# A change to a kernel

A Trainium2 kernel in raw Bass. Each change is traced through the code before it is run; then its result is given, and at the end why.

## The inputs

From the reference program:

~~~python
D_MODEL = 1024
BATCH = 1
SEQ = 1024
DEPTH = 2
DEC_BATCH = 1
DEC_SEQ = 32
PAST_LEN = 128
CHUNK = 64
N_META = 16
HEAD_DIM = 64
N_HEADS = 8
N_KV_HEADS = 2
N_GROUPS = N_HEADS // N_KV_HEADS
IDX_HEADS = 4
IDX_DIM = 64
ROT_DIM = HEAD_DIM // 4
ROPE_THETA = 500000.0
CONV_DIM = D_MODEL // 2
CONV_WIDTH = 3
D_FF = 4 * D_MODEL
TOPK_MAX = 256
Q_BLOCK = 128
EPS = 1e-6
Q_COLS = N_HEADS * HEAD_DIM
KV_COLS = N_KV_HEADS * HEAD_DIM
END_Q = Q_COLS
END_K = END_Q + KV_COLS
END_V = END_K + KV_COLS
END_IQ = END_V + IDX_HEADS * IDX_DIM
END_IK = END_IQ + IDX_DIM
END_IW = END_IK + IDX_HEADS
END_CB = END_IW + CONV_DIM
END_CC = END_CB + CONV_DIM
END_CX = END_CC + CONV_DIM
END_GA = END_CX + D_MODEL
D_IN = END_GA + D_MODEL
kernel_name = "hybrid_dsa_shortconv_stream_step"
_drawn_inputs = setup_inputs
def setup_inputs(seed: int = 0) -> dict:
    key = jax.random.key(seed)
    ks = jax.random.split(key, 16)
    f32 = jnp.float32
    def nrm(k, shape, scale):
        return jax.random.normal(k, shape, f32) * scale
    return {
        "x_prompt": nrm(ks[0], (BATCH, SEQ, D_MODEL), 1.0),
        "x_sample": nrm(ks[1], (DEC_BATCH, DEC_SEQ, D_MODEL), 1.0),
        "cache_k": nrm(ks[2], (DEPTH, DEC_BATCH, PAST_LEN, N_KV_HEADS, HEAD_DIM), 1.0),
        "cache_v": nrm(ks[3], (DEPTH, DEC_BATCH, PAST_LEN, N_KV_HEADS, HEAD_DIM), 1.0),
        "cache_kidx": nrm(ks[4], (DEPTH, DEC_BATCH, PAST_LEN, IDX_DIM), 1.0),
        "state_conv": nrm(ks[5], (DEPTH, DEC_BATCH, CONV_WIDTH - 1, CONV_DIM), 1.0),
        "meta_tokens": nrm(ks[6], (N_META, D_MODEL), 1.0),
        "norm_gains": 1.0 + nrm(ks[7], (DEPTH, 4, D_MODEL), 0.05),
        "w_in": nrm(ks[8], (DEPTH, D_MODEL, D_IN), D_MODEL ** -0.5),
        "conv_w": nrm(ks[9], (DEPTH, CONV_WIDTH, CONV_DIM), CONV_WIDTH ** -0.5),
        "w_attn_out": nrm(ks[10], (DEPTH, Q_COLS, D_MODEL), Q_COLS ** -0.5),
        "w_conv_out": nrm(ks[11], (DEPTH, CONV_DIM, D_MODEL), CONV_DIM ** -0.5),
        "w_o": nrm(ks[12], (DEPTH, D_MODEL, D_MODEL), D_MODEL ** -0.5),
        "w_up": nrm(ks[13], (DEPTH, D_MODEL, D_FF), D_MODEL ** -0.5),
        "w_down": nrm(ks[14], (DEPTH, D_FF, D_MODEL), D_FF ** -0.5),
    }
def setup_inputs(seed=0):
    import zlib
    import numpy as np
    out = dict(_drawn_inputs(seed))
    spreads = {}
    factors = {}
    for name, (base, spread) in spreads.items():
        noise = np.random.default_rng([zlib.crc32(name.encode()), seed]).standard_normal(out[name].shape)
        drawn = base * np.exp(spread * noise) if base else spread * noise
        out[name] = __import__('jax').numpy.asarray(drawn.astype(out[name].dtype))
    for name, factor in factors.items():
        out[name] = (out[name] * factor).astype(out[name].dtype)
    return out
~~~

## The kernel

This version passes the check below. Parts that the changes do not touch are left out, as marked.

~~~python
import numpy as np
import concourse.bass as bass
from concourse import mybir
from contextlib import ExitStack
F32, F32R, U32, BF16 = mybir.dt.float32, mybir.dt.float32r, mybir.dt.uint32, mybir.dt.bfloat16
I32 = mybir.dt.int32
ALU, ACT, AX = mybir.AluOpType, mybir.ActivationFunctionType, mybir.AxisListType
P = 128
D_MODEL, SEQ, DEPTH, DEC_SEQ, PAST = 1024, 1024, 2, 32, 128
CHUNK, N_META, HD, NH, NKV, NIDX, ROT = 64, 16, 64, 8, 2, 4, 16
CONV, D_FF, TOPK_P, TOPK_S, EPS = 512, 4096, 256, 40, 1e-6
GROUP = NH // NKV
KT = D_MODEL // P
META0, NEW0 = SEQ, SEQ + N_META
NTOK = SEQ + N_META + DEC_SEQ
T, NCH = 1074, 3
CW = T // NCH
PAST0, NKEY = NTOK, NTOK + PAST
SPECIAL = SEQ // P
MS = N_META + DEC_SEQ
ORDER = [SPECIAL] + list(range(SPECIAL))
ROWS = [P] * SPECIAL + [MS]
C_IK, C_K, C_V, C_IW = 768, 832, 960, 1088
QC, QG = 1092, 364
# ... lines 25 to 33 left out
EXT = [N_META + P * (i + 1) for i in range(SPECIAL)] + [MS + PAST]
RANKED = [SPECIAL] + list(range(1, SPECIAL))
SC_OFF, MB_OFF = {}, {}
# ... lines 37 to 40 left out
SC_COLS = _o
_o = 0
for _t in ORDER:
    MB_OFF[_t] = _o
    _o += EXT[_t]
MB_COLS = _o
BIG = 1e30
BITS = 31
def pieces(t):
    if t == SPECIAL:
        return [(0, META0, EXT[t])]
    out, c = [(0, META0, N_META)], N_META
    while c < EXT[t]:
        n = min(512 - c % 512, EXT[t] - c)
        out.append((c, c - N_META, n))
        c += n
    return out
def key_tiles(t):
# ... lines 59 to 64 stand in the diff
    ctx = ExitStack()
    with ctx:
        names = set()
        def sem(name):
            assert name not in names
            names.add(name)
            return ctx.enter_context(nc.semaphore(name))
# ... lines 72 to 82 left out
        def at(name, shape, dt, offset):
            return nc.alloc_sbuf_tensor_at(name, shape, dt, offset=offset)
        def own(name, shape, dt):
            return at(name, shape, dt, region(size(shape, dt)))
        ROW = (T * 4 + 31) // 32 * 32
        r_x = region(KT * T * 4 + 160)
        r_a = region(2 * KT * QC * 4)
        r_h = region(2 * KT * T * 4)
        r_q = region(10 * 256 * 4 + 2 * NKEY * 4)
        r_w = region(4 * 1024 * 4)
        X = at("X", [P, KT, T], F32, r_x)
        SC = at("SC", [P, SC_COLS], F32, r_x)
        MB = at("MB", [P, MB_COLS], BF16, r_x + SC_COLS * 4)
# ... lines 96 to 108 left out
        GS = at("GS", [P, 2, T], F32, r_a + KT * T * 4 + ROW)
        H = at("H", [P, 2, KT, T], F32R, r_h)
        HN = at("HN", [P, KT, T], F32, r_h + KT * T * 4)
# ... lines 112 to 121 stand in the diff
        SS = at("SS", [P, T], F32, r_q + 2 * ROW)
        RS = at("RS", [P, T], F32, r_q + 3 * ROW)
        W = at("W", [P, 2, 2, KT, P], F32R, r_w)
        ST = at("ST", [P, NBLK, P], F32R, r_w)
        R0 = at("R0", [P, EXT[7]], F32, r_w + NBLK * P * 4)
        KH = at("KH", [P, 4, P], F32R, r_w + NBLK * P * 4 + 4160)
        assert NBLK * P * 4 + 4160 + 2048 <= 16384 and EXT[7] * 4 <= 4160
        r_m = r_x + SC_COLS * 4
        R1 = at("R1", [P, EXT[7]], F32, r_m)
        QH = at("QH", [P, NH, P], F32R, r_m + 4160)
        PR = at("PR", [P, 3, PAST], F32, r_m + 4160 + 4096)
        assert 4160 + 4096 + 3 * PAST * 4 <= MB_COLS * 2
# ... lines 134 to 139 stand in the diff
        IQ = own("IQ", [P, 4, P], F32R)
        RT = own("RT", [P, 2, NROT, ROT], F32)
        WI = own("WI", [P, 2, NIDX], F32)
        CST = own("CST", [P, sum(CONST_COLS.values())], F32)
        cst, _c = {}, 0
        for k, n in CONST_COLS.items():
            cst[k] = CST[:, _c:_c + n]
# ... lines 147 to 162 stand in the diff
            return PS[:, b:b + n, 0:CW]
        def ch(ap):
            return ap.rearrange("p (c n) -> p c n", c=NCH)
        flat = PS[:, :, :].rearrange("p b n -> p (b n)")
        inputs_in = sem("inputs_in")
        x_in = [sem("x_in%d" % i) for i in range(4)]
        consts_ready = sem("consts_ready")
# ... lines 170 to 193 left out
        topk_step = sem("topk_step")
        gates_drained, gates_stored = sem("gates_drained"), [sem("gates_stored0"), sem("gates_stored1")]
        cc_drained, conv_drained, conv_step = sem("cc_drained"), sem("conv_drained"), sem("conv_step")
# ... lines 197 to 205 stand in the diff
        half_done = sem("half_done")
        half_drained, merge_step, merge_drained, m_hi, m_lo = (
            sem("half_drained"), sem("merge_step"), sem("merge_drained"), sem("m_hi"), sem("m_lo"))
        wo_drained = sem("wo_drained")
        up_scaled = sem("up_scaled")
# ... lines 211 to 225 stand in the diff
        def _(sp):
            sp.dma_start(CST[:, :], d["consts"]).then_inc(inputs_in, 16)
            with sp.Fori(0, DEPTH) as l:
                for k in range(KT):
                    sp.wait_ge(raw_split, l * NRAW + k + 1)
                    sp.dma_start(RAW[:, k % 2, :], d["w_qkv"][bass.ds(l * KT + k, 1), :, :]
                                 .rearrange("a p c -> p (a c)")).then_inc(raw_in[k % 2], 16)
                with sp.Fori(0, NSLAB // 2) as g:
                    for s in range(2):
                        sp.wait_ge(raw_split, l * NRAW + KT + g * 2 + s + 1)
                        sp.dma_start(RAW[:, s, 0:KT * P],
                                     d["w_slab"][bass.ds(l * NSLAB + g * 2 + s, 1), :, :]
                                     .rearrange("a p c -> p (a c)")).then_inc(raw_in[s], 16)
            sp.wait_ge(y_out, KT * 16)
            sp.wait_ge(conv_out, (DEPTH + 1) * 16)
            sp.wait_ge(cache_out, DEPTH * 9 * 16)
            sp.wait_ge(x_stored, 2 * DEPTH * KT * 16)
            sp.wait_ge(gates_stored[0], DEPTH * 8 * 16 + 16)
            sp.wait_ge(gates_stored[1], DEPTH * 8 * 16 + 16)
            sp.wait_ge(qs_stored, DEPTH * 9 * 16)
            sp.wait_ge(ks_stored, DEPTH * 9 * 16)
            sp.wait_ge(past_stored, DEPTH * 16)
        @block.gpsimd
        def _(g_):
            g_.memset(ones[:], 1.0).then_inc(ones_made, 1)
            g_.wait_ge(ones_made, 1)
            g_.sem_inc(raw_split, 2)
            def split(hi, lo, raw, count):
                one = ones[:, 0:1].broadcast_to(list(raw.shape))
                g_.tensor_tensor(hi, raw, one, ALU.mult).then_inc(hi_split, 1)
                g_.wait_ge(hi_split, count)
                g_.tensor_tensor(lo, raw, hi.bitcast(F32), ALU.subtract).then_inc(raw_split, 1)
            def add_squares(n):
                for j in range(KT - 1):
                    g_.wait_ge(sq_made, n * KT + j + 1)
                    if j:
                        g_.wait_ge(sq_added, n * KT + j)
                    g_.tensor_tensor(SS[:, :], SQ[:, j % 2, :], SS[:, :] if j else
                                     ones[:, 0:1].broadcast_to([P, T]), ALU.add if j else ALU.mult)\
                      .then_inc(sq_added, 1)
            with g_.Fori(0, DEPTH) as l:
                g_.wait_ge(down_drained, l * 32 + 2)
                for k in range(KT):
                    if k == 2:
                        add_squares(l * 4)
                    if k == 6:
                        g_.wait_ge(rs_bcast, l * 4 + 1)
                    g_.wait_ge(raw_in[k % 2], (l * (NRAW // 2) + k // 2 + 1) * 16)
                    split(WQ[:, 0, k, :], WQ[:, 1, k, :], RAW[:, k % 2, :], l * NRAW + k + 1)
                for s in range(2):
                    g_.wait_ge(turned, (l + 1) * 27)
                    if s == 1:
                        g_.wait_ge(idx_added, (l + 1) * 32)
                        g_.wait_ge(ks_stored, (l + 1) * 9 * 16)
                    g_.wait_ge(raw_in[s], (l * (NRAW // 2) + KT // 2 + 1) * 16)
# ... lines 281 to 283 left out
                def split_slabs(g0, g1):
                    with g_.Fori(g0, g1) as g:
                        for s in range(2):
                            g_.wait_ge(raw_in[s], (l * (NRAW // 2) + KT // 2 + g + 1) * 16)
                            g_.wait_ge(slab_done, l * NSLAB + g * 2 + s - 1)
# ... lines 289 to 295 left out
        def _(pe):
            def slab(l, i, s, b0, act, ks=range(KT), signal=True):
                ks = list(ks)
                for k in ks:
                    last = slab_step(s, b0, act, k, k == ks[0], k == ks[-1])
                last.then_inc(slab_done if signal else half_done, 1)
# ... lines 302 to 308 left out
            def first_slabs(act, ready, drained):
                for s in range(2):
                    drained(s)
                    for k in range(KT):
                        if s == 0:
                            ready(k)
                        last = slab_step(s, 3 * s, act, k, k == 0, k == KT - 1)
                    last.then_inc(slab_done, 1)
            def slab_in(l, i):
                pe.wait_ge(raw_split, l * NRAW + KT + i + 3)
            def sums(n):
                pe.wait_ge(sq_added, (n + 1) * KT)
                for t in range(9):
                    m = ROWS[t] if t < 8 else T - SEQ
                    last = nc.tensor.matmul(PS[0:m, 6, t:t + 1], SS[:, t * P:t * P + m], ones[:, 0:1],
                                            start=True, stop=True)
                last.then_inc(sums_done, 1)
            def broadcast(n, b0=0):
                for t in range(9):
                    pe.wait_ge(rs_done, n * 9 + t + 1)
                    m = ROWS[t] if t < 8 else T - SEQ
                    o = b0 * 512 + t * P if t < 8 or b0 == 0 else CW
                    last = nc.tensor.matmul(flat[:, o:o + m], ones[0:m, :], DN[0:m, t, 0:m],
                                            start=True, stop=True)
                last.then_inc(rs_bcast, 1)
# ... lines 334 to 340 stand in the diff
                pe.wait_ge(rs_copied, (l * 4 + 1) * 2)
                def proj(n, ks=range(KT)):
                    if n >= 9:
                        return
                    t = ORDER[n]
                    m = ROWS[t]
                    if n and 0 in ks:
                        pe.wait_ge(sb_copied, l * 9 + n)
                    for k in ks:
# ... lines 350 to 353 left out
                        for a, w in ((0, 0), (0, 1), (1, 0)):
                            for b in range(3):
                                last = nc.tensor.matmul(PS[0:m, b, 0:QG], H[:, a, k, t * P:t * P + m],
# ... lines 357 to 359 left out
                    if KT - 1 in ks:
                        last.then_inc(proj_done, 1)
                def turn(n, blocks, b0, evacs):
# ... lines 363 to 365 left out
                    for i, blk in enumerate(blocks):
                        o = (b0 + i // 4) * 512 + (i % 4) * P
                        last = nc.tensor.matmul(flat[:, o:o + m], ST[0:m, blk, :], identr[0:m, 0:m],
                                                start=True, stop=True)
                    last.then_inc(turned, 1)
                def scores(n, h):
# ... lines 372 to 380 left out
                    for dst, key, w in pieces(t):
                        for x in range(2):
                            last = nc.tensor.matmul(flat[0:m, 2560 + dst:2560 + dst + w],
# ... lines 384 to 408 left out
                for j in range(4):
                    for w in range(3):
                        i = 3 * j + w
                        if i == 0:
                            for k in range(4, KT):
                                last = slab_step(0, 0, H, k, False, k == KT - 1)
                            last.then_inc(slab_done, 1)
# ... lines 416 to 433 left out
                pe.wait_ge(gates_drained, (l + 1) * NGATE + 2)
                pe.wait_ge(v_put, (l + 1) * 9)
                pe.wait_ge(v_ones, l + 1)
# ... lines 437 to 481 stand in the diff
                    m = ROWS[t]
# ... lines 483 to 508 stand in the diff
                        pe.wait_ge(o_hi, (l + 1) * 18)
                        pe.wait_ge(o_lo, (l + 1) * 18)
                        pe.wait_ge(half_drained, l * NMERGE + g * 2 + s + 1)
# ... lines 512 to 531 left out
                for s in range(2):
                    slab_in(l, S_MLP + s)
                    for k in range(KT):
# ... lines 535 to 539 left out
                        last = slab_step(s, 3 * s, H, k, k == 0, k == KT - 1)
                    last.then_inc(slab_done, 1)
# ... lines 542 to 573 left out
        def _(act):
            def copy(out, in_):
                return nc.scalar.activation(out, in_, ACT.Copy)
            def square(n, j):
                if j >= 2:
                    act.wait_ge(sq_added, n * KT + j - 1)
                nc.scalar.activation(SQ[:, j % 2, :], X[:, j, :], ACT.Square).then_inc(sq_made, 1)
            def std(n, b0=0):
                nc.scalar.activation(SQRT[:, :], cst["ident"][:, 0:1], ACT.Sqrt).then_inc(act_self, 1)
                act.wait_ge(sums_done, n + 1)
                nc.scalar.activation(MEAN[:, 0, 0:8], PS[:, 6, 0:8], ACT.Copy,
                                     scale=1.0 / D_MODEL, bias=EPS).then_inc(act_self, 1)
                nc.scalar.activation(MEAN[0:T - SEQ, 0, 8:9], PS[0:T - SEQ, 6, 8:9], ACT.Copy,
                                     scale=1.0 / D_MODEL, bias=EPS).then_inc(act_self, 1)
# ... lines 588 to 590 left out
                copy(RS[:, 0:SEQ], flat[:, b0 * 512:b0 * 512 + SEQ]).then_inc(rs_copied, 1)
                o = CW if b0 else SEQ
                copy(RS[:, SEQ:T], flat[:, o:o + T - SEQ]).then_inc(rs_copied, 1)
            def split_h(l):
                for j in range(KT):
                    act.wait_ge(norm_used, l * 3 * KT + j + 1)
                    copy(H[:, 0, j, :], HN[:, j, :]).then_inc(h_hi, 1)
            def residual_load(l, w):
                act.wait_ge(slab_done, l * NSLAB + (S_MLP + (NFB * 16 - 8) * w))
                act.wait_ge(x_stored, (l * 2 + w + 1) * KT * 16)
                for half in range(2):
                    act.dma_start(XT[:, half * 4:half * 4 + 4, :], d["x_keep"][:, half * 4:half * 4 + 4, :])\
                       .then_inc(xt_in[half], 16)
            def keep(j):
                act.dma_start(d["x_keep"][:, j, :], X[:, j, :]).then_inc(x_stored, 16)
            for i in range(4):
# ... lines 607 to 614 stand in the diff
                act.sem_inc(s_, 16)
            act.sem_inc(x_new, KT)
            with act.Fori(0, DEPTH) as l:
                for j in range(KT):
                    act.wait_ge(x_in[j // 2], 16)
                    act.wait_ge(x_new, l * 2 * KT + j + 1)
                    square(l * 4, j)
                for j in range(KT):
                    keep(j)
                std(l * 4)
                act.wait_ge(rs_bcast, l * 4 + 1)
                act.dma_start(V[:, 9, :, 0:HD], d["past_v"][bass.ds(l, 1)].rearrange("a p x n -> p (a x) n"))\
# ... lines 627 to 632 left out
                copy(IK[:, 0, PAST0:NKEY], PR[:, 0, :]).then_inc(past_hi, 1)
                copy(KH[:, 0:4:2, :], PR[:, 1:3, :]).then_inc(past_hi, 1)
                def relu_scores(n, h):
# ... lines 636 to 642 left out
                    dst = (R0, R1)[h % 2]
# ... lines 644 to 714 left out
                def conv_hi_copy(j):
                    act.wait_ge(conv_drained, l * 8 + 2 * j + 2)
                    copy(A[:, 0, 4 + j, :], CB[:, :]).then_inc(conv_hi, 1)
                for j in range(4):
# ... lines 719 to 721 left out
                    copy(ch(CC[:, :]), bank(3 * (3 * j % 2))).then_inc(cc_drained, 1)
# ... lines 723 to 741 left out
                def q_load(a):
                    m = ROWS[ORDER[a]]
                    act.dma_start(QS[:, a % 3, :, 0:m].bitcast(F32), d["qs_keep"][ORDER[a], :, :, 0:m])\
                        .then_inc(qs_in[a % 3], 16)
                for i, cols in enumerate((slice(META0, NKEY), slice(0, META0))):
                    act.dma_start(KS[:, :, cols].bitcast(F32), d["ks_keep"][:, :, cols]).then_inc(ks_in[i], 16)
                    q_load(i)
                q_load(2)
                def o_hi_copy(i):
                    a, kv = divmod(i, NKV)
# ... lines 752 to 768 stand in the diff
                while i < 18:
                    o_hi_copy(i)
                    i += 1
# ... lines 772 to 784 left out
                act.wait_ge(pv_done, (l + 1) * NU)
# ... lines 786 to 791 left out
                for s in range(2):
                    n = l * NMERGE + NMERGE - 2 + s
                    act.wait_ge(merge_step, n + 1)
                    copy(H[:, 0, NMERGE - 2 + s, :], MM[:, s, :]).then_inc(m_hi, 1)
# ... lines 796 to 804 left out
                for j in range(KT):
                    act.wait_ge(x_new, (l * 2 + 1) * KT + j + 1)
                    nc.scalar.activation(H[:, 0, j, :], X[:, j, :], ACT.Copy,
                                         scale=cst["gain"][:, bass.ds(l * 32 + 16 + j, 1)]).then_inc(h_hi, 1)
# ... lines 809 to 831 left out
        def _(dve):
# ... lines 833 to 843 left out
            def inv_rms(n):
                v, s, r = (MEAN[:, i, :] for i in range(3))
                dve.wait_ge(std_done, n + 1)
                V_.reciprocal(r, s).then_inc(rs_step, 1)
                dve.wait_ge(rs_step, n * 4 + 1)
                V_.tensor_tensor(r, v, r, ALU.mult).then_inc(rs_step, 1)
                dve.wait_ge(rs_step, n * 4 + 2)
                V_.tensor_tensor(s, s, r, ALU.add).then_inc(rs_step, 1)
                dve.wait_ge(rs_step, n * 4 + 3)
                V_.reciprocal(r, s).then_inc(rs_step, 1)
                dve.wait_ge(rs_step, n * 4 + 4)
                for t in range(9):
                    m = ROWS[t] if t < 8 else T - SEQ
                    V_.tensor_scalar(DN[0:m, t, 0:m], cst["ident"][0:m, 0:m], MEAN[0:m, 2, t:t + 1], 2.0,
                                     ALU.mult, ALU.mult).then_inc(rs_done, 1)
            def scale_row(l, w, j):
                V_.scalar_tensor_tensor(X[:, j, :] if w % 2 else HN[:, j, :], X[:, j, :], cst["gain"][:, bass.ds(l * 32 + w * 8 + j, 1)],
                                        RS[:, :], ALU.mult, ALU.mult).then_inc(norm_used, 1)
# ... lines 862 to 871 left out
            def lo_row(l, j):
                dve.wait_ge(x_new, (l * 2 + 1) * KT + j + 1)
                dve.wait_ge(h_hi, (l * 2 + 1) * KT + j + 1)
                V_.scalar_tensor_tensor(H[:, 1, j, :], X[:, j, :], cst["gain"][:, bass.ds(l * 32 + 16 + j, 1)],
                                        H[:, 0, j, :].bitcast(F32), ALU.mult, ALU.subtract).then_inc(h2_lo, 1)
            def residual(l, w):
                n = l * 4 + 2 * w + 1
                dve.wait_ge(rs_copied, (n + 1) * 2)
                for j in range(KT):
                    scale_row(l, 2 * w + 1, j)
                    dve.wait_ge(norm_used, (l * 3 + 1 + w) * KT + j + 1)
                    dve.wait_ge(xt_in[j // 4], (l * 2 + w + 1) * 16)
                    V_.tensor_tensor(X[:, j, :], X[:, j, :], XT[:, j, :], ALU.add).then_inc(x_new, 1)
                    if w == 0 and j:
# ... lines 886 to 892 stand in the diff
                dve.sem_inc(s_, 2)
            for s_ in (merge_drained, half_drained):
                dve.sem_inc(s_, 1)
            dve.wait_ge(inputs_in, 16)
            with dve.Fori(0, DEPTH) as l:
                add_square(l * 4, KT - 1)
                inv_rms(l * 4)
                dve.wait_ge(rs_bcast, l * 4 + 1)
                V_.memset(V[:, :, :, HD:P], 1.0).then_inc(v_ones, 1)
                normed_split(l, 0, l * 2)
                dve.wait_ge(past_hi, (l + 1) * 2)
                V_.tensor_tensor(IK[:, 1, PAST0:NKEY], PR[:, 0, :], IK[:, 0, PAST0:NKEY].bitcast(F32),
# ... lines 905 to 907 left out
                def rotate(n):
# ... lines 909 to 916 left out
                    V_.tensor_tensor(RT[0:m, 0, :, :], heads[:, :, 0:ROT], cos, ALU.mult).then_inc(rope_step, 1)
                    V_.tensor_tensor(RT[0:m, 1, :, 0:hr], heads[:, :, hr:ROT], sin[:, :, 0:hr],
                                     ALU.mult).then_inc(rope_step, 1)
                    V_.tensor_tensor(RT[0:m, 1, :, hr:ROT], heads[:, :, 0:hr], sin[:, :, hr:ROT],
                                     ALU.mult).then_inc(rope_step, 1)
# ... lines 922 to 925 left out
                    V_.tensor_tensor(heads[:, :, 0:ROT], RT[0:m, 0, :, :], RT[0:m, 1, :, :],
                                     ALU.add).then_inc(roped, 1)
                def lo_parts(n):
# ... lines 929 to 933 left out
                    V_.tensor_tensor(ST[0:m, 0:12, HD:P], SB[0:m, 0:C_IK].rearrange("p (h c) -> p h c", c=HD),
                                     ST[0:m, 0:12, 0:HD].bitcast(F32), ALU.subtract).then_inc(st_lo, 1)
                    for half in range(2):
                        V_.tensor_tensor(ST[0:m, 13:18:2, half * HD:(half + 1) * HD],
                                         SB[0:m, C_IK:C_V].rearrange("p (h c) -> p h c", c=HD),
                                         ST[0:m, 12:18:2, 0:HD].bitcast(F32), ALU.subtract).then_inc(st_lo, 1)
                def add_scores(n, h):
# ... lines 941 to 944 left out
                    row = SC[0:m, SC_OFF[t]:SC_OFF[t] + EXT[t]]
# ... lines 946 to 966 left out
                def by_segment(pick, b0):
                    for c, nb, lo, hi, col in segs:
                        n = nb * (hi - lo)
                        o, x = (ap.rearrange("p (c n) -> p c n", c=nb) for ap in pick(c * CW + lo, col, n))
                        last = V_.tensor_tensor(o, PS[:, b0 + c:b0 + c + nb, lo:hi], x, ALU.mult)
# ... lines 972 to 1006 left out
                def did(ins):
                    ins.then_inc(topk_step, 1)
                    k_[0] += 1
                def settled():
                    dve.wait_ge(topk_step, l * N_TOPK + k_[0])
                def row(t):
# ... lines 1013 to 1032 left out
                for b in range(BITS - 1, -1, -1):
# ... lines 1034 to 1042 left out
                    if b < BITS - 1 and step == 0 and 1 <= j <= 4:
                        conv_lo_part(j - 1)
                    if b < BITS - 1 and step < 2 and j < 4:
                        (conv_input, conv_gate)[step](j)
                    settled()
                did(V_.tensor_tensor(TC[:], TU[:], TX[:], ALU.bitwise_xor))
                settled()
                dve.wait_ge(cache_out, (l + 1) * 9 * 16)
# ... lines 1051 to 1057 stand in the diff
                    kth = TC[0:m, c:c + 1].bitcast(F32)
                    did(V_.tensor_scalar(mask, row(t), kth, cst["negk"][0:m, c:c + 1], ALU.is_gt, ALU.add,
                                         accum_out=CNT[0:m, c:c + 1]))
                    did(V_.tensor_scalar(eq, row(t), kth, None, ALU.is_equal))
                    settled()
                    did(V_.tensor_scalar(NEED[0:m, c:c + 1], CNT[0:m, c:c + 1], -1.0, None, ALU.mult))
                    if t == SPECIAL:
                        did(V_.tensor_tensor_scan(rank[:, MS:e], eq[:, MS:e], eq[:, MS:e], 0.0,
                                                  ALU.add, ALU.max))
                        settled()
                        did(V_.tensor_tensor_scan(rank[:, 0:MS], eq[:, 0:MS], eq[:, 0:MS], rank[:, e - 1:e],
                                                  ALU.add, ALU.max))
                    else:
                        did(V_.tensor_tensor_scan(rank, eq, eq, 0.0, ALU.add, ALU.max))
                    settled()
                    did(V_.scalar_tensor_tensor(eq, rank, NEED[0:m, c:c + 1], eq, ALU.is_le, ALU.mult))
# ... lines 1074 to 1118 stand in the diff
                    dve.wait_ge(o_hi, l * 18 + i + 1)
# ... lines 1120 to 1142 stand in the diff
                        n = l * NMERGE + g * 2 + s
                        dve.wait_ge(half_done, n + 1)
                        dve.wait_ge(gate_in[s], (l * 4 + g + 1) * 32)
                        V_.tensor_tensor(ch(MBB[:, :]), bank(3), ch(GB[:, s, :]), ALU.mult)\
                            .then_inc(merge_drained, 1)
                        dve.wait_ge(slab_done, l * NSLAB + S_MERGE + g * 2 + s + 1)
                        V_.tensor_tensor(ch(MA[:, :]), bank(0), ch(GA[:, s, :]), ALU.mult)\
# ... lines 1150 to 1152 left out
                        V_.tensor_tensor(MM[:, s, :], MA[:, :], MBB[:, :], ALU.add).then_inc(merge_step, 1)
# ... lines 1154 to 1167 left out
                V_.memset(X[:, :, :], 0.0).then_inc(acc_zero, 1)
                def up(b):
                    with dve.Fori(0, 4) as g:
                        for s in range(2):
# ... lines 1172 to 1175 left out
                            V_.tensor_tensor(SQ[:, s, :], SQ[:, s, :], RS[:, :], ALU.mult).then_inc(up_scaled, 1)
                            dve.wait_ge(up_scaled, i + 1)
                            V_.tensor_tensor(SQ[:, s, :], SQ[:, s, :], SQ[:, s, :], ALU.mult).then_inc(up_sq, 1)
# ... lines 1179 to 1183 left out
                def down(b, j, s):
                    row_ = X[:, bass.ds(j, 1), :].rearrange("p a (c n) -> p (a c) n", c=NCH)
# ... lines 1186 to 1234 left out
        both = _slab(np.concatenate([w_attn_out[l], w_conv_out[l]], 0))
# ... lines 1236 to 1254 left out
    for k, shape in OUTS.items():
# ... lines 1256 to 1276 left out
~~~

## The check

Each version is built for the chip and then run in the instruction-level simulator with its race detector on. The run must end, and the outputs must be finite and agree with the reference within bounds. A version can fail by a data race, a semaphore race, a deadlock, NaN or inf, wrong values, a read of memory that it has not written, or a refusal by the build. The simulator fills memory that was never written with NaN and refuses most reads of bytes that still belong to an earlier tile.

## Change 1, to the kernel above

~~~diff
--- before.py
+++ after.py
@@ -59,6 +59,13 @@
     if t == SPECIAL:
         return [(0, META0, MS, SPECIAL), (MS, PAST0, PAST, SPECIAL + 1)]
     return [(N_META + P * j, P * j, P, j) for j in range(t + 1)] + [(0, META0, N_META, SPECIAL)]
+def row_pieces(t):
+    return pieces(t) if EXT[t] <= 1024 else [(0, 0, 512), (512, 512, 512)]
+NGRP = 9 * NKV
+ROW_UNITS = [(i, g) for i in range(NGRP) for g in range(0 if EXT[ORDER[i // NKV]] <= 1024 else -1, GROUP)]
+ROW_NO = {u: k for k, u in enumerate(ROW_UNITS)}
+NROW = len(ROW_UNITS)
+LONG = max(EXT)
 CONST_COLS = {"gain": DEPTH * 4 * KT, "convw": DEPTH * 3 * 4, "state": DEPTH * 4 * 2,
               "rcos": 9 * ROT, "rsin": 9 * ROT, "negk": 8, "posk": 8, "adm": EXT[SPECIAL], "ident": P}
 def build(nc, d):
@@ -112,10 +119,12 @@
         KS = at("KS", [P, 4, NKEY], F32R, r_h)
         r_k = r_h + 16 * NKEY
         QS = at("QS", [P, 3, NH, P], F32R, r_k)
-        DG = at("DG", [P, 2, GROUP, P], F32R, r_k + 12288)
-        PT = at("PT", [P, 3, 512], F32, r_k + 12288 + 4096)
-        RD = at("RD", [HD, 512], F32, r_k + 12288 + 4096 + 6144)
-        O2 = at("O2", [P, 2, 2, P], F32, r_k + 12288 + 4096 + 6144 + 2048)
+        PA = at("PA", [P, 2 * GROUP, LONG], F32, r_k + 12288)
+        PB = at("PB", [P, GROUP, LONG], F32, r_x)
+        O2 = at("O2", [P, 2, 2, P], F32, r_k + 12288 + 2 * GROUP * LONG * 4)
+        assert 16 * NKEY + 12288 + 2 * GROUP * LONG * 4 + 2048 <= 2 * KT * T * 4 and GROUP * LONG <= SC_COLS
+        def prob(i, g):
+            return PA[:, i % 3 * GROUP + g, :] if i % 3 < 2 else PB[:, g, :]
         V = at("V", [P, 10, NKV, P], F32, r_q)
         IK = at("IK", [P, 2, NKEY], F32R, r_q + 10 * 256 * 4)
         SQ = at("SQ", [P, 2, T], F32, r_q)
@@ -134,6 +143,7 @@
         PASS = at("PASS", [P, SC_COLS], BF16, r_q + 10 * 256 * 4)
         assert SC_COLS * 2 <= 2 * NKEY * 4
         RANK = at("RANK", [P, EXT[7]], F32, r_q + 10 * 256 * 4)
+        PT = at("PT", [P, 3, 512], F32, r_q + 10 * 256 * 4)
         XT = at("XT", [P, KT, T], F32, r_h)
         DN = at("DN", [P, 9, P], F32, r_a + 2 * KT * QC * 4 - 9 * P * 4)
         RAW = own("RAW", [P, 2, QC], F32)
@@ -147,16 +157,17 @@
             _c += n
         SQRT = own("SQRT", [P, 1], F32)
         identr = own("identr", [P, P], F32R)
-        bigI = own("bigI", [P, GROUP, P], BF16)
         ones = own("ones", [P, P], F32)
-        onesr = own("onesr", [P, P], F32R)
         MEAN = own("MEAN", [P, 3, 9], F32)
         TU = own("TU", [P, 8], U32)
         TX = own("TX", [P, 8], U32)
         TC = own("TC", [P, 8], U32)
         CNT = own("CNT", [P, 8], F32)
         NEED = own("NEED", [P, 8], F32)
-        MX = own("MX", [P, 2, NH], F32)
+        LEAST = own("LEAST", [P, 3 * GROUP], F32)
+        TAIL = own("TAIL", [P, GROUP], F32)
+        DEN = own("DEN", [P, 3 * GROUP], F32)
+        RDEN = own("RDEN", [P, 3 * GROUP], F32)
         CO = own("CO", [P, 4, 4], F32)
         PS = ctx.enter_context(nc.psum_tensor("PS", [P, 8, 512], F32))
         def bank(b, n=3):
@@ -197,9 +208,10 @@
         conv_hi, conv_lo, conv_out = sem("conv_hi"), sem("conv_lo"), sem("conv_out")
         conv_tap = sem("conv_tap")
         qs_in, ks_in = [sem("qs_in0"), sem("qs_in1"), sem("qs_in2")], [sem("ks_in0"), sem("ks_in1")]
-        logit_done, max_done, diag_made = sem("logit_done"), sem("max_done"), sem("diag_made")
-        lt_done, pt_made, pv_done = sem("lt_done"), sem("pt_made"), sem("pv_done")
-        rden_made, o_made, o_hi, o_lo = sem("rden_made"), sem("o_made"), sem("o_hi"), sem("o_lo")
+        logit_done, masked, tail_masked = sem("logit_done"), sem("masked"), sem("tail_masked")
+        exp_done, rden_made, p_ready = sem("exp_done"), sem("rden_made"), sem("p_ready")
+        turned_p, pt_made, pv_done = sem("turned_p"), sem("pt_made"), sem("pv_done")
+        o_made, o_hi, o_lo = sem("o_made"), sem("o_hi"), sem("o_lo")
         pads_zero, mask0 = sem("pads_zero"), sem("mask0")
         rs_step = sem("rs_step")
         gate_in = [sem("gate_in0"), sem("gate_in1")]
@@ -211,15 +223,9 @@
         up_drained, up_sq, a_hi, a_lo = sem("up_drained"), sem("up_sq"), sem("a_hi"), sem("a_lo")
         acc_zero, down_drained = sem("acc_zero"), sem("down_drained")
         y_out = sem("y_out")
-        N_TOPK = 8 + 11 + 11 * BITS + 1 + 8 * 6 + 1
+        N_TOPK = 8 + 11 + 11 * BITS + 1 + 8 * 7 + 1
         STEPS = [(a, kv, kt) for a in range(9) for kv in range(NKV) for kt in range(len(key_tiles(ORDER[a])))]
         NU = len(STEPS)
-        def logit_col(a, h):
-            return 512 * (h_no(a, h) % 3) if narrow(a) else 0
-        def narrow(a):
-            return all(EXT[ORDER[i]] <= 512 for i in range(a + 1))
-        def h_no(a, h):
-            return NH * a + h
         ENDS = [u + 1 for u, (_, _, kt) in enumerate(STEPS) if u + 1 == NU or STEPS[u + 1][2] == 0]
         block = ctx.enter_context(nc.Block())
         @block.sync
@@ -334,7 +340,7 @@
             def norm(n):
                 sums(n)
                 broadcast(n)
-            pe.wait_ge(consts_ready, 4)
+            pe.wait_ge(consts_ready, 2)
             pe.wait_ge(ones_made, 1)
             with pe.Fori(0, DEPTH) as l:
                 norm(l * 4)
@@ -437,45 +443,41 @@
                 pe.wait_ge(past_in, (l + 1) * 32)
                 pe.wait_ge(mask0, (l + 1) * 2)
                 pe.wait_ge(topk_step, (l + 1) * N_TOPK)
-                def logits(a, h):
+                def logits(i, g):
+                    a, kv = divmod(i, NKV)
                     t = ORDER[a]
-                    m, kv = ROWS[t], h // GROUP
-                    if h == 0 and a < 2:
-                        pe.wait_ge(ks_in[a], (l + 1) * 16)
-                    if h == 0:
+                    m, k = ROWS[t], ROW_NO[i, g]
+                    if kv == 0 and (i, g - 1) not in ROW_NO:
+                        if a < 2:
+                            pe.wait_ge(ks_in[a], (l + 1) * 16)
                         pe.wait_ge(qs_in[a % 3], (l * 3 + a // 3 + 1) * 16)
-                    if narrow(a):
-                        if h_no(a, h) > 2:
-                            pe.wait_ge(max_done, l * 72 + h_no(a, h) - 2)
+                    if k >= 2:
+                        pe.wait_ge(masked, l * NROW + k - 1)
+                    c0 = 1024 * (k % 2)
+                    if g < 0:
+                        units = [(q, N_META * q, META0, N_META) for q in range(GROUP)]
                     else:
-                        pe.wait_ge(max_done, l * 72 + h_no(a, h))
-                    c0 = logit_col(a, h)
-                    for dst, key, w in pieces(t):
-                        out = flat[0:m, c0 + dst:c0 + dst + w]
+                        units = [(g, dst, key, w) for dst, key, w in row_pieces(t)]
+                    for q, dst, key, w in units:
                         for x in range(2):
-                            nc.tensor.matmul(out, QS[:, a % 3, h, 0:m], KS[:, 2 * kv + x, key:key + w],
-                                             start=(x == 0), stop=False)
-                        last = nc.tensor.matmul(out, bigI[0:m, 0, 0:m],
-                                                MB[0:m, MB_OFF[t] + dst:MB_OFF[t] + dst + w],
-                                                start=False, stop=True)
+                            last = nc.tensor.matmul(flat[0:m, c0 + dst:c0 + dst + w],
+                                                    QS[:, a % 3, GROUP * kv + q, 0:m],
+                                                    KS[:, 2 * kv + x, key:key + w],
+                                                    start=(x == 0), stop=(x == 1))
                     last.then_inc(logit_done, 1)
-                def logits_t(u):
+                def turn_p(u):
                     a, kv, kt = STEPS[u]
-                    t = ORDER[a]
+                    t, i = ORDER[a], NKV * a + kv
                     m = ROWS[t]
-                    dst, key, w, _ = key_tiles(t)[kt]
-                    if kt == 0:
-                        pe.wait_ge(diag_made, (l * 18 + 2 * a + kv + 1) * 4)
-                    if u >= 3:
-                        pe.wait_ge(pt_made, l * NU + u - 2)
-                    out = PS[0:w, 3 + u % 3, 0:GROUP * m].rearrange("p (g m) -> p g m", g=GROUP)
-                    q = QS[:, a % 3, GROUP * kv:GROUP * (kv + 1), 0:m]
-                    nc.tensor.matmul(out, KS[:, 2 * kv, key:key + w], q, start=True, stop=False)
-                    nc.tensor.matmul(out, KS[:, 2 * kv + 1, key:key + w], q, start=False, stop=False)
-                    nc.tensor.matmul(out, MB[0:m, MB_OFF[t] + dst:MB_OFF[t] + dst + w],
-                                     bigI[0:m, :, 0:m], start=False, stop=False)
-                    nc.tensor.matmul(out, onesr[0:m, 0:w], DG[0:m, kv, :, 0:m],
-                                     start=False, stop=True).then_inc(lt_done, 1)
+                    dst, _, w, _ = key_tiles(t)[kt]
+                    if u >= 2:
+                        pe.wait_ge(pt_made, l * NU + u - 1)
+                    for g in range(GROUP):
+                        if kt == 0:
+                            pe.wait_ge(p_ready, (l * NGRP + i) * GROUP + g + 1)
+                        last = nc.tensor.transpose(PS[0:w, 4 + u % 2, g * m:(g + 1) * m],
+                                                   prob(i, g)[0:m, dst:dst + w], cst["ident"][0:m, 0:m])
+                    last.then_inc(turned_p, 1)
                 def values(u):
                     a, kv, kt = STEPS[u]
                     t = ORDER[a]
@@ -483,26 +485,27 @@
                     _, _, w, vt = key_tiles(t)[kt]
                     pe.wait_ge(pt_made, l * NU + u + 1)
                     if kt == 0 and a > 0:
-                        pe.wait_ge(o_made, (l * 18 + 2 * (a - 1) + kv + 1) * 2)
+                        pe.wait_ge(o_made, (l * NGRP + NKV * (a - 1) + kv + 1) * 2)
                     nc.tensor.matmul(PS[:, 6 + kv, 0:GROUP * m], V[0:w, vt, kv, :],
                                             PT[0:w, u % 3, 0:GROUP * m],
                                      start=(kt == 0), stop=(kt == len(key_tiles(t)) - 1))\
                         .then_inc(pv_done, 1)
-                for h in range(NH):
-                    logits(0, h)
-                logits_t(0)
-                logits_t(1)
+                for i, g in ROW_UNITS:
+                    if i < 2:
+                        logits(i, g)
+                turn_p(0)
                 for u, (a, kv, kt) in enumerate(STEPS):
-                    if u + 2 < NU:
-                        logits_t(u + 2)
+                    i, n = NKV * a + kv, len(key_tiles(ORDER[a]))
+                    for j, g in ROW_UNITS:
+                        if j == i + 2 and min(max(g, 0), n - 1) == kt:
+                            logits(j, g)
+                    if u + 1 < NU:
+                        turn_p(u + 1)
                     values(u)
-                    for h in range(GROUP):
-                        if a + 1 < 9 and h * len(key_tiles(ORDER[a])) // GROUP == kt:
-                            logits(a + 1, GROUP * kv + h)
                 with pe.Fori(0, NMERGE // 2) as g:
                     for s in range(2):
                         pe.wait_ge(conv_lo, (l + 1) * 4)
-                        pe.wait_ge(max_done, (l + 1) * 72)
+                        pe.wait_ge(masked, (l + 1) * NROW)
                         slab_in(l, S_MERGE + g * 2 + s)
                         pe.wait_ge(merge_drained, l * NMERGE + g * 2 + s + 1)
                         slab(l, g, s, 3, A, range(4, 8), signal=False)
@@ -607,8 +610,6 @@
                 act.dma_start(X[:, 2 * i:2 * i + 2, :], d["xT"][:, 2 * i:2 * i + 2, :]).then_inc(x_in[i], 16)
             act.wait_ge(inputs_in, 16)
             copy(identr[:], cst["ident"][:]).then_inc(consts_ready, 1)
-            nc.scalar.activation(bigI[:, :, :], cst["ident"][:].unsqueeze(1).broadcast_to([P, GROUP, P]),
-                                 ACT.Copy, scale=BIG).then_inc(consts_ready, 1)
             for s_ in (gates_drained, wo_drained, up_drained):
                 act.sem_inc(s_, 2)
             for s_ in (gates_stored[0], gates_stored[1], conv_out):
@@ -752,17 +753,27 @@
                     t, m = ORDER[a], ROWS[ORDER[a]]
                     act.wait_ge(o_made, (l * 18 + i + 1) * 2)
                     copy(A[:, 0, 2 * kv:2 * kv + 2, t * P:t * P + m], O2[:, i % 2, :, 0:m]).then_inc(o_hi, 1)
+                def exponent(i, g):
+                    t, c = ORDER[i // NKV], i % 3 * GROUP + g
+                    m, row = ROWS[t], prob(i, g)[0:ROWS[t], 0:EXT[t]]
+                    act.wait_ge(masked, l * NROW + ROW_NO[i, g] + 1)
+                    nc.scalar.activation(row, row, ACT.Exp, bias=LEAST[0:m, c:c + 1], scale=-1.0,
+                                         accum_out=DEN[0:m, c:c + 1]).then_inc(exp_done, 1)
+                for g in range(GROUP):
+                    exponent(0, g)
                 i = 0
                 for u, (a, kv, kt) in enumerate(STEPS):
-                    t = ORDER[a]
-                    m, w = ROWS[t], key_tiles(t)[kt][2]
-                    act.wait_ge(lt_done, l * NU + u + 1)
+                    t, now = ORDER[a], NKV * a + kv
+                    m, w, n = ROWS[t], key_tiles(t)[kt][2], len(key_tiles(t))
+                    if kv == 0 and kt == 0 and 0 < a < 7:
+                        q_load(a + 2)
+                    act.wait_ge(turned_p, l * NU + u + 1)
                     if u >= 3:
                         act.wait_ge(pv_done, l * NU + u - 2)
-                    nc.scalar.activation(PT[0:w, u % 3, 0:GROUP * m], PS[0:w, 3 + u % 3, 0:GROUP * m],
-                                         ACT.Exp, scale=HD ** -0.5).then_inc(pt_made, 1)
-                    if u in ENDS and kv == 0 and a > 0 and a + 2 < 9:
-                        q_load(a + 2)
+                    copy(PT[0:w, u % 3, 0:GROUP * m], PS[0:w, 4 + u % 2, 0:GROUP * m]).then_inc(pt_made, 1)
+                    for g in range(GROUP):
+                        if now + 1 < NGRP and min(g, n - 1) == kt:
+                            exponent(now + 1, g)
                     if i + 1 < len(ENDS) and u == ENDS[i + 1] + 1:
                         o_hi_copy(i)
                         i += 1
@@ -886,7 +897,6 @@
                         lo_row(l, j - 1)
                 if w == 0:
                     lo_row(l, KT - 1)
-            V_.memset(onesr[:].bitcast(F32), 1.0).then_inc(consts_ready, 1)
             V_.memset(MEAN[:, :, :], 1.0)
             V_.memset(CNT[:], 0.0).then_inc(consts_ready, 1)
             for s_ in (a_lo, down_drained):
@@ -1051,7 +1061,7 @@
                 dve.wait_ge(qs_stored, (l + 1) * 9 * 16)
                 V_.memset(MB[:, MB_OFF[0]:MB_OFF[0] + EXT[0]], 0.0).then_inc(mask0, 1)
                 dve.wait_ge(mask0, l * 2 + 1)
-                V_.memset(MB[0:CHUNK, MB_OFF[0] + N_META + CHUNK:MB_OFF[0] + EXT[0]], -1.0).then_inc(mask0, 1)
+                V_.memset(MB[0:CHUNK, MB_OFF[0] + N_META + CHUNK:MB_OFF[0] + EXT[0]], -BIG).then_inc(mask0, 1)
                 for c, t in enumerate(RANKED):
                     m, e = ROWS[t], EXT[t]
                     mask, eq, rank = MB[0:m, MB_OFF[t]:MB_OFF[t] + e], SB[0:m, 0:e], RANK[0:m, 0:e]
@@ -1074,45 +1084,53 @@
                     settled()
                     did(V_.scalar_tensor_tensor(mask, mask, 1.0, eq, ALU.subtract, ALU.add))
                     settled()
+                    did(V_.tensor_scalar(mask, mask, BIG, None, ALU.mult))
+                    settled()
                 assert k_[0] == N_TOPK, (k_[0], N_TOPK)
                 dve.wait_ge(gates_stored[0], (l + 1) * 8 * 16 + 16)
                 dve.wait_ge(gates_stored[1], (l + 1) * 8 * 16 + 16)
                 V_.memset(A[:, :, 0:4, NTOK:T].bitcast(F32), 0.0).then_inc(pads_zero, 1)
-                def maximum(a, h):
-                    c0 = logit_col(a, h)
-                    dve.wait_ge(logit_done, l * 72 + h_no(a, h) + 1)
-                    V_.tensor_reduce(MX[0:ROWS[ORDER[a]], a % 2, h:h + 1],
-                                     flat[0:ROWS[ORDER[a]], c0:c0 + EXT[ORDER[a]]], AX.X, ALU.max,
-                                     negate=True).then_inc(max_done, 1)
-                def diagonals(a, kv):
-                    m = ROWS[ORDER[a]]
-                    dve.wait_ge(max_done, l * 72 + 8 * a + GROUP * (kv + 1))
-                    if a:
-                        dve.wait_ge(lt_done, l * NU + ENDS[2 * (a - 1) + kv])
-                    for g in range(GROUP):
-                        h = GROUP * kv + g
-                        V_.tensor_scalar(DG[0:m, kv, g, 0:m], cst["ident"][0:m, 0:m], MX[0:m, a % 2, h:h + 1],
-                                         None, ALU.mult).then_inc(diag_made, 1)
-                def invert(i, half):
-                    a, kv = divmod(i, NKV)
-                    n = 2 * ROWS[ORDER[a]]
-                    if half == 0:
-                        dve.wait_ge(pv_done, l * NU + ENDS[i])
-                        if i:
-                            dve.wait_ge(o_made, (l * 18 + i) * 2)
-                    V_.reciprocal(RD[0:HD, half * n:(half + 1) * n], PS[HD:P, 6 + kv, half * n:(half + 1) * n])\
-                        .then_inc(rden_made, 1)
+                def mask_row(i, g):
+                    a = i // NKV
+                    t, k = ORDER[a], ROW_NO[i, g]
+                    m, c0, c = ROWS[t], 1024 * (k % 2), i % 3 * GROUP + g
+                    dve.wait_ge(logit_done, l * NROW + k + 1)
+                    if i >= 3:
+                        dve.wait_ge(turned_p, l * NU + ENDS[i - 3])
+                    if g < 0:
+                        for q in range(GROUP):
+                            last = V_.tensor_tensor_reduce(
+                                prob(i, q)[0:m, 0:N_META], flat[0:m, c0 + N_META * q:c0 + N_META * (q + 1)],
+                                MB[0:m, MB_OFF[t]:MB_OFF[t] + N_META], -HD ** -0.5, 3e38, ALU.add, ALU.min,
+                                TAIL[0:m, q:q + 1])
+                            last.then_inc(tail_masked, 1)
+                        V_.sem_inc(masked, 1)
+                        return
+                    first, w = row_pieces(t)[0][1], sum(w for _, _, w in row_pieces(t))
+                    lo, start = EXT[t] - w, 3e38
+                    if lo:
+                        dve.wait_ge(tail_masked, (l * NKV + i % NKV) * GROUP + g + 1)
+                        start = TAIL[0:m, g:g + 1]
+                    V_.tensor_tensor_reduce(prob(i, g)[0:m, lo:lo + w], flat[0:m, c0:c0 + w],
+                                            MB[0:m, MB_OFF[t] + lo:MB_OFF[t] + lo + w], -HD ** -0.5, start,
+                                            ALU.add, ALU.min, LEAST[0:m, c:c + 1]).then_inc(masked, 1)
+                def normalise(i, g):
+                    t, c, n = ORDER[i // NKV], i % 3 * GROUP + g, (l * NGRP + i) * GROUP + g + 1
+                    m, row_ = ROWS[t], prob(i, g)[0:ROWS[t], 0:EXT[t]]
+                    dve.wait_ge(exp_done, n)
+                    V_.reciprocal(RDEN[0:m, c:c + 1], DEN[0:m, c:c + 1]).then_inc(rden_made, 1)
+                    dve.wait_ge(rden_made, n)
+                    V_.tensor_scalar(row_, row_, RDEN[0:m, c:c + 1], None, ALU.mult).then_inc(p_ready, 1)
                 def outputs(i):
                     a, kv = divmod(i, NKV)
                     m = ROWS[ORDER[a]]
-                    dve.wait_ge(rden_made, (l * 18 + i + 1) * 2)
+                    dve.wait_ge(pv_done, l * NU + ENDS[i])
                     if i > 1:
                         dve.wait_ge(o_lo, l * 18 + i - 1)
                     for odd in range(2):
                         o = PS[0:HD, 6 + kv, 0:GROUP * m].rearrange("p (g o m) -> p g o m", o=2, m=m)
-                        r = RD[0:HD, 0:GROUP * m].rearrange("p (g o m) -> p g o m", o=2, m=m)
-                        V_.tensor_tensor(O2[odd * HD:(odd + 1) * HD, i % 2, :, 0:m], o[:, :, odd, :],
-                                         r[:, :, odd, :], ALU.mult).then_inc(o_made, 1)
+                        V_.tensor_copy(O2[odd * HD:(odd + 1) * HD, i % 2, :, 0:m], o[:, :, odd, :])\
+                            .then_inc(o_made, 1)
                 def o_lo_part(i):
                     a, kv = divmod(i, NKV)
                     t, m = ORDER[a], ROWS[ORDER[a]]
@@ -1120,23 +1138,21 @@
                     V_.tensor_tensor(A[:, 1, 2 * kv:2 * kv + 2, t * P:t * P + m], O2[:, i % 2, :, 0:m],
                                      A[:, 0, 2 * kv:2 * kv + 2, t * P:t * P + m].bitcast(F32),
                                      ALU.subtract).then_inc(o_lo, 1)
-                for kv in range(NKV):
-                    for h in range(GROUP * kv, GROUP * (kv + 1)):
-                        maximum(0, h)
-                    diagonals(0, kv)
-                for i in range(9 * NKV + 1):
-                    a, kv = divmod(i, NKV)
-                    for g in range(GROUP):
-                        if a + 1 < 9:
-                            maximum(a + 1, GROUP * kv + g)
-                        if i and g < 2:
-                            invert(i - 1, g)
-                        if i and g == 2:
+                for i, g in ROW_UNITS:
+                    if i < 2:
+                        mask_row(i, g)
+                for g in range(GROUP):
+                    normalise(0, g)
+                for i in range(NGRP + 1):
+                    for g in range(-1, GROUP):
+                        if (i + 2, g) in ROW_NO:
+                            mask_row(i + 2, g)
+                        if g == 0 and i:
                             outputs(i - 1)
-                    if a + 1 < 9:
-                        diagonals(a + 1, kv)
-                    if i > 1:
-                        o_lo_part(i - 2)
+                        if g == 2 and i > 1:
+                            o_lo_part(i - 2)
+                        if g >= 0 and i + 1 < NGRP:
+                            normalise(i + 1, g)
                 o_lo_part(9 * NKV - 1)
                 with dve.Fori(0, NMERGE // 2) as g:
                     for s in range(2):
~~~

### Trace

1. The diff, hunk by hunk.
- Adds `row_pieces`, `NGRP` = 18, `ROW_UNITS`, `ROW_NO`, `NROW`, `LONG`.
- Drops DG, RD, old PT; adds PA (r_h), PB (r_x), `prob`; moves O2.
- PT moves to r_q, over IK/PASS/RANK.
- Drops bigI, onesr, MX; adds LEAST, TAIL, DEN, RDEN.
- New semaphores masked, tail_masked, exp_done, p_ready, turned_p.
- `N_TOPK` counts 7 steps per ranked tile; `logit_col`, `narrow`, `h_no` go.
- PE waits `consts_ready` 2.
- `logits(i, g)` writes banks 0-1 or 2-3; `turn_p` transposes into banks 4/5.
- `values` wait rewritten; new PE loop; merge waits on `masked`.
- ACT: bigI copy removed.
- ACT: `exponent` in place with `accum_out`; PT made by copy; `q_load` moved.
- DVE: onesr memset removed; mask value -BIG; an extra multiply by BIG.
- DVE: `mask_row`, `normalise`, copying `outputs`, new loop.

2. Counts. EXT = 144, 272, ..., 912, 1040 for t = 0..7, and 176 for t = 8. ORDER = [8,0..7], so only groups i = 16, 17 (t = 7) have a g = -1 unit: NROW = 72 + 2 = 74; ROW_NO (16,-1) = 64, (16,0..3) = 65..68, (17,-1) = 69, (17,0..3) = 70..73. `consts_ready`: the identr copy and the CNT memset remain, 2 increments, matching the wait. `N_TOPK`: the printed tile body has 6 `did` plus the new one, 7, with one extra for SPECIAL; 8*7+1 agrees.

3. Space. 16*1200 = 19200; +12288 = 31488; +8*1040*4 = 33280 gives 64768; +2048 = 66816, against 2*8*1074*4 = 68736. It fits by 1920 bytes. PB is 4160 floats; SC_COLS is formed in lines left out, and the assert keeps PB below MB. PT is 6144 bytes of the 9600 after V.

4. Aliases. PT over RANK: the first PT write follows `turned_p`, and PE waited `topk_step` (l+1)*N_TOPK. PB over SC: written by DVE after the last `settled()`. PA over H/HN bytes: `mask_row` follows `logit_done`, after PE's `gates_drained` wait. O2 is written after `pv_done`. All are ordered.

5. Logit banks. Unit k uses column 1024*(k%2); PE waits `masked >= k-1`, DVE waits `logit_done >= k+1`. k = 2 waits 1, the read of unit 0. For t = 7, `row_pieces` covers keys 0..1023 in two banks, and `lo` = 1040-1024 = 16 matches the row layout (meta first). For t = 6, pieces end at 912 and none crosses 512. Each piece starts its own group in turn, so bit clearing touches only finished pieces.

6. QS slot. `q_load(a+2)` now runs at the first step of tile a without a wait, overwriting slot (a-1)%3. ACT has already issued `exponent(2a, 3)` in group 2a-1, which waited `masked` past every logits unit of group 2a-1, the last reader of that slot. The wait sits on ACT before the DMA, which closes it. Loads a = 1..6 bring tiles 3..8; each slot gets 3 per layer, as `l*3 + a//3 + 1` expects.

7. Deadlock? DVE `mask_row(i+2, g)` needs `turned_p >= ENDS[i-1]`; PE issues that last `turn_p` before group i's logits. PE's `turn_p` for (i+1, kt 0) needs `p_ready` of group i+1, which needs `exponent(i+1, 3)`; ACT issues it at kt = min(3, n-1) of group i after a copy needing only `turned_p` u+1 and `pv_done` u-2. With n = 2 (a = 0): PE at kt 1 issues logits g = 1,2,3; logits(i+2,3) needs mask_row(i+2,1), which DVE reaches after normalise(i+1,0), needing exponent(i+1,0) at ACT kt 0. Mask_row(i+2,2) follows normalise(i+1,1), needing ACT step kt 1, whose `turned_p` came one step earlier. `values` at kt 0 needs outputs(i-2), issued in DVE trip i-1. `o_lo_part(i-2)` in trip i needs `o_hi_copy(i-2)`, issued at u = ENDS[i-1]+1, kt 1 of group i. No cycle appears.

8. Ring of three prob slots. LEAST, DEN, RDEN column `i%3*4+g` are rewritten for group i+3 only after `turned_p >= ENDS[i]`, which implies normalise and exponent of group i completed. PT slot u%3 waits `pv_done` u-2; banks 4/5 wait `pt_made` u-1. These close.

9. Operands. The transpose reads fp32 `prob` and fp32 `cst["ident"]` into fp32 PSUM, at most 4*128 = 512 columns, one bank. `tensor_tensor_reduce` has one PSUM tensor input; the Trainium skill, "PSUM — Partial Sum Buffer", allows at most one. Its argument rules are not printed. The values: out = -(logit+mask)/8, LEAST its minimum, exp(-out + LEAST) is the stable softmax numerator.

10. The g = -1 branch. The four reduces carry `last.then_inc(tail_masked, 1)`, and then `V_.sem_inc(masked, 1)` stands alone, with no wait on `tail_masked` before it. The Trainium skill, "PSUM — Partial Sum Buffer", warns that a sequencer-only increment waits for dispatch only and is no completion signal. Who relies on it? For (16,-1), k = 64, the reduces read `flat[0:128, 0:64]`, bank 0. The increment takes `masked` to 65. PE's logits(16,1), k = 66, waits `masked >= 65` and writes `c0` = 0, columns 0..511 of bank 0, starting with the 64 columns being read. PE never waits `tail_masked`; its other waits (`pt_made`, `p_ready` of group 14) precede these reduces in DVE order. Nothing orders the matmul after the reads. The same holds for k = 69 and k = 71 in bank 2.

11. The count itself. Just before the branch in DVE trip i = 14 stands normalise(14,3), and before it mask_row(15,3) with `.then_inc(masked, 1)`, k = 63. DVE waits between them: `exp_done` for group 14, `rden_made`, `logit_done` 65 (needing `masked` 63 only), `turned_p`. None is a wait on `masked` 64. Could the value 64 come from mask_row(15,3) or from the `sem_inc`? ACT's `exponent(15,3)` waits `masked >= 64`. DVE's `rden_made` wait is met by a later instruction on the strict-FIFO queue, so the increment of k = 63 lands first, and this wait links it to the sequencer increment. This is no semaphore race.

12. TAIL. mask_row(16,g) waits `tail_masked >= g+1` (l = 0), mask_row(17,g) 5..8, before reading TAIL. The rewrite of TAIL[q] by (17,-1) follows its read by mask_row(16,q); the `logit_done` 70 wait implies `masked` 68, covering g ≤ 2, while g = 3 has only DVE queue order, a weaker write-after-read point met after step 10.

13. Weighing. Counts, space, rings and the wait graph hold. The missing order in step 10 exists on every schedule: a PE write to bank 0 against DVE reads released by a bare sequencer increment, first met at group 16 of layer 0. The forecast is a data race on PSUM at logits(16,1).

Verdict before the run: it fails with a data race (chance of passing: 22 in 100).

### Result

The version failed with a data race.

~~~text
PsumBankConflict: PSUM bank conflict (core 0): PE WRITE(PS) and the earlier DVE READ(PS) both use PSUM bank 0, partitions 0-31, and nothing orders them: the earlier instruction is DVE instruction #918 and engine PE is only synchronized with DVE instructions through #911.
Prior Instruction I-11619 : DVE TENSOR_TENSOR_REDUCE_ADD_MIN out=[dt.float32@PA_69_set+7280:[[8320, 128], [1, 16]], dt.float32@TAIL_104_set+3:[[4, 128], [1, 1]]] in=[dt.float32@PS_set+48:[[4096, 128], [1, 16]], dt.bfloat16@MB_51_set+3872:[[4912, 128], [1, 16]], 300000000000000000000000000000000000000, -0.125] isa_opcode=174 verify=True op_name=TENSOR_TENSOR_REDUCE_ADD_MIN rd1_en=True subdim=0 shape=CustomDveShape.TTSS imm2=0.0 row=1 perf_max=0 stateful=False 
Current Instruction I-4356 :  PE Matmult wait:S[masked]>=R[PE_tmp_4353] out=[dt.float32@PS_set:[[4096, 128], [1, 512]]] in=[dt.float32r@KS_67_set:[[4800, 128], [1, 512]], dt.float32r@QS_68_set+2176:[[3072, 128], [1, 128]]] start_tensor_calc=True stop_tensor_calc=False tile_size=(128, 128) tile_position=(0, 0) 
~~~

## Trying a fix

Step 10 found it. DVE #918 is the q = 3 reduce of `mask_row(16, -1)`: `PS_set+48`, `TAIL+3`. PE's `QS_68_set+2176` is slot 2, head 1, so `logits(16, 1)`, released by the bare `V_.sem_inc(masked, 1)`. That increment must follow the completion of all four reduces.

~~~diff
--- before.py
+++ after.py
@@ -1105,4 +1105,5 @@
                                 TAIL[0:m, q:q + 1])
                             last.then_inc(tail_masked, 1)
+                        dve.wait_ge(tail_masked, (l * NKV + i % NKV + 1) * GROUP)
                         V_.sem_inc(masked, 1)
                         return
~~~

Each layer adds 4 to `tail_masked` for i = 16 and 4 for i = 17, so the new wait asks for 4, 8, 12, 16 and covers all four reduces of its branch. The awaited reduces are already issued, so no cycle arises. The remaining risk is a fault hidden in the merge or in layer 1, where left-out lines share the regions; the printed waits look sufficient. Chance of passing: 83 in 100.

The patched version passed the check.

The run confirms that the wait removes the reported conflict and that nothing behind it fails in the simulator; the patched version was not run on a chip. It cures the fault: the bare increment remains, but now follows four completed reduces. The wait also makes DVE hold `mask_row(16, 0)` and `mask_row(17, 0)` for all four reduces, where `TAIL` needs one. The printed lines show no other `sem_inc` that releases a bank after reads.

## Why change 1 failed

The rule is in the Trainium skill, "PSUM — Partial Sum Buffer": a sequencer-only increment waits for dispatch, not completion, and two engines must not use one bank and quadrant at once. Before the change, `.then_inc(max_done, 1)` on the `tensor_reduce` itself released these banks. By that page a chip could get a collision error and wrong reads.

The trace in hindsight. Step 10 decided it: it named the bare increment, the count that PE waits for and the bank.

Step 11's order holds without the patch too: the `sem_inc` follows a wait on `rden_made`, raised by a reciprocal that DVE issued after k = 63.

Step 12's rewrite of TAIL has more than queue order: in trip 14 `normalise(15, 3)` follows `mask_row(16, 3)` and waits `rden_made` on a reciprocal issued after that read, before trip 15 reaches (17,-1). Steps 3 and 9 rested on what was not printed (`SC_COLS`, the reduce's argument rules); the build accepted both.

To carry over. When a change frees a PSUM bank for a matmul by a semaphore count, check that the increment that stands for the last read of the bank is attached to the instruction that makes that read, or to a later one that completes after it, or follows a wait on its completion; a bare `sem_inc` right after the reads signals dispatch only.
